# A change to a kernel

A Trainium2 kernel in Tile. Each change is traced through the code before it is run; then its result is given, and at the end why.

## The inputs

From the reference program:

~~~python
D_MODEL = 1024
BATCH = 1
SEQ = 256
DEPTH = 2
GRID_W = 64
BLOCK = 128
EPS = 1e-6
RET_HEADS = 4
RET_DIM = 64
RET_W = RET_HEADS * RET_DIM
LRU_BLOCKS = 4
LRU_BLOCK_DIM = 64
LRU_W = LRU_BLOCKS * LRU_BLOCK_DIM
LRU_CONV = 4
LRU_C = 8.0
ATT_HEADS = 8
ATT_KV_HEADS = 2
ATT_GROUP = ATT_HEADS // ATT_KV_HEADS
ATT_DIM = 64
ATT_W = ATT_HEADS * ATT_DIM
KV_W = ATT_KV_HEADS * ATT_DIM
ROPE_BASE = 10000.0
MIX_W = RET_W + LRU_W + ATT_W
IN_W = 4 * RET_W + 2 * LRU_W + ATT_W + 2 * KV_W
PEER_HEADS = 8
PEER_KEYS = 128
PEER_EXPERTS = PEER_KEYS * PEER_KEYS
PEER_HALF = 128
PEER_QDIM = 2 * PEER_HALF
PEER_TOPK = 16
PEER_CHUNK = 128
kernel_name = "hybrid_ret_lru_gqa_peer_encoder"
_drawn_inputs = setup_inputs
def setup_inputs(seed: int = 0) -> dict:
    key = jax.random.key(seed)
    ks = jax.random.split(key, 24)
    L, D = DEPTH, D_MODEL
    f32 = jnp.float32
    nrm = lambda k, shape, s: jax.random.normal(k, shape, f32) * s
    x = nrm(ks[0], (BATCH, SEQ, D), 1.0)
    ln1_w = 1.0 + nrm(ks[1], (L, D), 0.01)
    w_in = nrm(ks[2], (L, D, IN_W), D ** -0.5)
    base = jnp.log(1.0 - 2.0 ** (-5.0 - jnp.arange(RET_HEADS, dtype=f32)))
    ret_log_decay = base[None, None, :] * (1.0 + nrm(ks[3], (L, 2, RET_HEADS), 0.05))
    ret_gn_w = 1.0 + nrm(ks[4], (L, RET_W), 0.01)
    lru_conv_w = nrm(ks[5], (L, LRU_CONV, LRU_W), LRU_CONV ** -0.5)
    lru_conv_b = nrm(ks[6], (L, LRU_W), 0.01)
    lru_gate_w = nrm(ks[7], (L, 2, 2, LRU_BLOCKS, LRU_BLOCK_DIM, LRU_BLOCK_DIM), LRU_BLOCK_DIM ** -0.5)
    lru_gate_b = nrm(ks[8], (L, 2, 2, LRU_W), 0.01)
    a_c = jax.random.uniform(ks[9], (L, 2, LRU_W), f32, 0.9, 0.999)
    a0 = a_c ** (1.0 / LRU_C)
    lru_lambda = jnp.log(a0) - jnp.log1p(-a0)
    attn_q_norm = 1.0 + nrm(ks[10], (L, ATT_DIM), 0.01)
    attn_k_norm = 1.0 + nrm(ks[11], (L, ATT_DIM), 0.01)
    w_out = nrm(ks[12], (L, MIX_W, D), (2.0 * MIX_W) ** -0.5)
    ln2_w = 1.0 + nrm(ks[13], (L, D), 0.01)
    peer_wq = nrm(ks[14], (L, D, PEER_HEADS * PEER_QDIM), D ** -0.5)
    peer_keys = nrm(ks[15], (L, PEER_HEADS, 2, PEER_KEYS, PEER_HALF), PEER_HALF ** -0.5)
    peer_u = nrm(ks[16], (L, PEER_EXPERTS, D), D ** -0.5)
    peer_v = nrm(ks[17], (L, PEER_EXPERTS, D), D ** -0.5)
    lnf_w = 1.0 + nrm(ks[18], (D,), 0.01)
    return {"x": x, "ln1_w": ln1_w, "w_in": w_in, "ret_log_decay": ret_log_decay,
            "ret_gn_w": ret_gn_w, "lru_conv_w": lru_conv_w, "lru_conv_b": lru_conv_b,
            "lru_gate_w": lru_gate_w, "lru_gate_b": lru_gate_b, "lru_lambda": lru_lambda,
            "attn_q_norm": attn_q_norm, "attn_k_norm": attn_k_norm, "w_out": w_out,
            "ln2_w": ln2_w, "peer_wq": peer_wq, "peer_keys": peer_keys, "peer_u": peer_u,
            "peer_v": peer_v, "lnf_w": lnf_w}
def setup_inputs(seed=0):
    import zlib
    import numpy as np
    out = dict(_drawn_inputs(seed))
    spreads = {}
    factors = {'ln1_w': 7.085,
     'ret_gn_w': 8.0,
     'lru_gate_b': 8.0,
     'attn_q_norm': 8.0,
     'attn_k_norm': 8.0,
     'ln2_w': 8.0,
     'peer_wq': 2.716,
     'peer_keys': 2.721,
     'peer_u': 3.024,
     'peer_v': 2.724,
     'lnf_w': 5.813}
    for name, (base, spread) in spreads.items():
        noise = np.random.default_rng([zlib.crc32(name.encode()), seed]).standard_normal(out[name].shape)
        drawn = base * np.exp(spread * noise) if base else spread * noise
        out[name] = __import__('jax').numpy.asarray(drawn.astype(out[name].dtype))
    for name, factor in factors.items():
        out[name] = (out[name] * factor).astype(out[name].dtype)
    return out
~~~

## The kernel

This version passes the check below.

~~~python
from contextlib import ExitStack
import numpy as np
import concourse.bass as bass
import concourse.tile as tile
from concourse import mybir
from concourse._compat import with_exitstack
F32 = mybir.dt.float32
F32R = mybir.dt.float32r
F16 = mybir.dt.float16
U32 = mybir.dt.uint32
AF = mybir.ActivationFunctionType
ALU = mybir.AluOpType
AX = mybir.AxisListType
PSUM = bass.MemoryType.PSUM
P = 128
D = 1024
T = 256
NT = 2
DEPTH = 2
EPS = 1e-6
ND = D // P
RH = 4
HD = 64
NK = 128
PH = 8
TOPK = 16
MUL, ADD, SUB, POW, EQ = ALU.mult, ALU.add, ALU.subtract, ALU.pow, ALU.is_equal
BIG = 3.0e38
GC = 0.7978845608028654
GA = 0.044715
GS = 2.0 ** 14
SW = 64
CG = 105
NR = 11
NROW = D + 2 * HD + 256 + 2 * RH
TAIL = 4
HL = 4
RAW = 4
WP0, WP1 = "VG", "G"
UP0, UP1, UP2, VP2, VP3, VP4 = "G", "G", "V", "V", "GVV", "V"
WA = 72
TB = 8
B_H0, B_H1, B_Y0 = 2.2, 1.9, 1.8
LAG = 8.0
def constants():
    f = np.float32
    ident = np.eye(P, dtype=f)
    t = np.arange(T, dtype=f)
    lin = np.linspace(0.0, 1.0, HD // 2, dtype=f)
    ret_inv = (f(1.0) / np.power(f(10000.0), lin, dtype=f)).astype(f)
    ang = (t[:, None] * ret_inv[None, :]).astype(f)
    ang = np.concatenate([ang, ang], -1)
    rc, rs = np.cos(ang).astype(f), np.sin(ang).astype(f)
    rs[:, :32] *= -1
    n = HD // 4
    ax_inv = np.power(f(10000.0), (-np.arange(n, dtype=f) / f(n)).astype(f), dtype=f)
    rows = (np.arange(T) // 64).astype(f)
    cols = (np.arange(T) % 64).astype(f)
    ar = (rows[:, None] * ax_inv[None]).astype(f)
    ac = (cols[:, None] * ax_inv[None]).astype(f)
    aa = np.concatenate([ar, ar, ac, ac], -1)
    acs, asn = np.cos(aa).astype(f), np.sin(aa).astype(f)
    asn[:, 0:16] *= -1
    asn[:, 32:48] *= -1
    rope = np.stack([rc, rs, acs, asn], 1).reshape(NT, P, 4, HD).transpose(1, 0, 2, 3)
    j = np.arange(T)[:, None]
    i = np.arange(T)[None, :]
    mn = np.stack([np.maximum(i - j, 0), np.maximum(j - i, 0)], 0).astype(f)
    mn = mn.reshape(2, NT, P, T).transpose(2, 0, 1, 3)
    iota = np.broadcast_to(np.arange(P, dtype=f), (P, P))
    return {
        "c_ident": np.ascontiguousarray(ident),
        "c_rope": np.ascontiguousarray(rope),
        "c_mn": np.ascontiguousarray(mn),
        "c_iota": np.ascontiguousarray(iota),
    }
class Side:
    def __init__(self):
        self.q = []
        self.debt = 0.0
    def add(self, gen):
        self.q.append(gen)
    def adv(self, us):
        self.debt += us
        while self.q and self.debt > 0:
            try:
                self.debt -= next(self.q[0])
            except StopIteration:
                self.q.pop(0)
        if not self.q:
            self.debt = 0.0
    def flush(self):
        self.adv(1e9)
@with_exitstack
def trunk(ctx, tc, x, rows, lru_col, lru_gw, w_in, w_out, ln2_w, peer_wq, peer_kt, peer_ut, peer_v, lnf_w,
          c_ident, c_rope, c_mn, c_iota, out, layers=DEPTH, do_peer=True):
    nc = tc.nc
    V, A, G, TE = nc.vector, nc.scalar, nc.gpsimd, nc.tensor
    cp = ctx.enter_context(tc.tile_pool(name="cp", bufs=1))
    sp = ctx.enter_context(tc.tile_pool(name="sp", bufs=2))
    ps = ctx.enter_context(tc.tile_pool(name="ps", bufs=2, space=PSUM))
    side = Side()
    def acc_tile():
        return ps.tile([P, 512], F32, tag="acc", bufs=4, name="acc")
    def tr_tile():
        return ps.tile([P, 512], F32, tag="tr", bufs=2, name="tr")
    def hd_tile():
        return ps.tile([P, 512], F32, tag="hd", bufs=2, name="hd")
    def raw_tile():
        return sp.tile([P, D], F32, tag="raw", bufs=RAW, name="raw")
    def hl_tiles():
        return (sp.tile([P, D], F32R, tag="hi", bufs=HL, name="hi"),
                sp.tile([P, D], F32R, tag="lo", bufs=HL, name="lo"))
    def eng(pattern, a):
        return G if pattern[a % len(pattern)] == "G" else V
    def split(src, hi, lo, lo_eng=None):
        A.activation(hi, src, AF.Copy)
        (lo_eng or V).tensor_sub(lo, src, hi.bitcast(F32))
    mhalf = cp.tile([P, 32], F32, name="mhalf")
    V.memset(mhalf, -0.5)
    warm = cp.tile([P, 1], F32, name="warm")
    A.activation(warm, mhalf[:, :1], AF.Square)
    xs = cp.tile([P, NT, D], F32, name="xs")
    for tt in range(NT):
        nc.sync.dma_start(xs[:, tt], x[0, tt * P:(tt + 1) * P])
    ident = cp.tile([P, P], F32, name="ident")
    rope = cp.tile([P, NT, 4, HD], F32, name="rope")
    iota = cp.tile([P, P], F32, name="iota")
    pcol = cp.tile([P, 2, DEPTH * NR], F32, name="pcol")
    marks = {}
    seen = [None]
    def mark(i):
        marks[i.ins.engine] = i.ins
    def later():
        st = ExitStack()
        for i in marks.values():
            st.enter_context(tc.issue_after(i))
        return st
    def norm_rows(wrow, tt, xn, add=None):
        st = sp.tile([P, 3], F32, tag="nst", bufs=4, name="nst")
        sq = sp.tile([P, 512], F16, tag="junk", bufs=1, name="junk")
        hs = [slice(hf * 512, (hf + 1) * 512) for hf in range(2)]
        for hf, o in enumerate(hs):
            if add is not None:
                V.tensor_add(xs[:, tt, o], xs[:, tt, o], add[hf])
            A.activation(sq, xs[:, tt, o], AF.Square, scale=1.0 / 32, accum_out=st[:, hf:hf + 1])
        with tc.issue_after(seen[0]) if tt else ExitStack():
            V.tensor_mul(xn[:, hs[0]], xs[:, tt, hs[0]], wrow[:, hs[0]])
        sm = V.tensor_scalar(st[:, 2:3], st[:, 0:1], st[:, 1:2], EPS, op0=ADD, op1=ADD)
        rs = sp.tile([P, 1], F32, tag="nrs", bufs=4, name="nrs")
        mark(G.tensor_tensor(rs, st[:, 2:3], mhalf[:, :1], op=POW))
        seen[0] = sm.ins
        with tc.issue_after(sm.ins):
            V.tensor_mul(xn[:, hs[1]], xs[:, tt, hs[1]], wrow[:, hs[1]])
        for o in hs:
            V.tensor_scalar(xn[:, o], xn[:, o], rs, None, op0=MUL)
            yield o
    def norm_T(wb, hiT, loT, tt, add=None):
        xn = raw_tile()
        for o in norm_rows(wb, tt, xn, add):
            pt = tr_tile()
            for k in range(4):
                c = o.start + k * P
                TE.transpose(pt[:, k * P:(k + 1) * P], xn[:, c:c + P], ident)
            pv = pt.rearrange("p (k t) -> p k t", k=4)
            c = o.start // P
            o3 = (slice(None), slice(c, c + 4), slice(tt * P, (tt + 1) * P))
            mark(A.activation(hiT[o3], pv, AF.Copy))
            mark(V.tensor_sub(loT[o3], pv, hiT[o3].bitcast(F32)))
    def three(o, lh, ll, rh, rl, first, last, skip=False):
        TE.matmul(o, lh, rh, start=first, stop=False, skip_group_check=skip)
        TE.matmul(o, lh, rl, start=False, stop=False, skip_group_check=skip)
        TE.matmul(o, ll, rh, start=False, stop=last, skip_group_check=skip)
    hT = cp.tile([P, ND, T], F32R, name="hT")
    lT = cp.tile([P, ND, T], F32R, name="lT")
    iotT = cp.tile([P, P, TB], F16, name="iotT")
    hgb = cp.tile([P, 2, DEPTH, 4], F32, name="hgb")
    c2 = cp.tile([P, 2, DEPTH, 2], F32, name="c2")
    def setup():
        V.tensor_copy(iotT, iota.unsqueeze(2).to_broadcast([P, P, TB]))
        NL = 2 * DEPTH * 2
        lam = cp.tile([P, 2, DEPTH, 2], F32, name="lam")
        for l in range(DEPTH):
            V.tensor_copy(lam[:, :, l], pcol[:, :, l * NR + 9:l * NR + 11])
            V.tensor_scalar(hgb[:, :, l], pcol[:, :, l * NR + 5:l * NR + 9], 0.5, None, op0=MUL)
        lamf = lam.rearrange("p a b c -> p (a b c)")
        lt = [cp.tile([P, NL], F32, name=f"lt{i}") for i in range(5)]
        V.scalar_tensor_tensor(lt[0], lamf, -1.0, lamf, op0=MUL, op1=ALU.max)
        A.activation(lt[1], lt[0], AF.Exp, scale=-1.0)
        V.tensor_scalar(lt[2], lt[1], 2.0, None, op0=ADD)
        V.reciprocal(lt[2], lt[2])
        V.tensor_mul(lt[1], lt[1], lt[2])
        V.tensor_mul(lt[2], lt[1], lt[1])
        V.memset(lt[3], 1.0 / 15.0)
        for c in (13, 11, 9, 7, 5, 3, 1):
            V.tensor_mul(lt[3], lt[3], lt[2])
            V.tensor_scalar(lt[3], lt[3], 1.0 / c, None, op0=ADD)
        V.scalar_tensor_tensor(lt[3], lt[3], 2.0, lt[1], op0=MUL, op1=MUL)
        V.tensor_scalar(lt[4], lamf, -1.0, 0.0, op0=MUL, op1=ALU.max)
        V.tensor_add(lt[3], lt[3], lt[4])
        V.tensor_scalar(c2.rearrange("p a b c -> p (a b c)"), lt[3], 2.0, None, op0=MUL)
    def mix(l, mp, ms):
        mixH = mp.tile([P, ND, T], F32R, name="mixH")
        mixL = mp.tile([P, ND, T], F32R, name="mixL")
        row = mp.tile([P, NROW], F32, name="row")
        gwt = mp.tile([P, 2, 4, P], F32, name="gwt")
        mnt = mp.tile([P, 2, NT, T], F32, tag="hh", name="mnt")
        for hf in range(2):
            o = slice(hf * 512, (hf + 1) * 512)
            nc.scalar.dma_start(row[:, o], rows[l:l + 1, o].to_broadcast([P, 512]))
        if l == 0:
            nc.scalar.dma_start(ident, c_ident)
        qkw = row[:, D:D + 2 * HD].rearrange("p (q e) -> p q e", q=2)
        gnw = row[:, D + 128:D + 384]
        lg = row[:, D + 384:D + 392]
        for tt in range(NT):
            norm_T(row[:, :D], hT, lT, tt, None if l == 0 else pend[tt])
        dec = mp.tile([P, RH, NT, T], F32, name="dec")
        acw = mp.tile([P, NT, 2, HD], F32, name="acw")
        asw = mp.tile([P, NT, 2, HD], F32, name="asw")
        def tables():
            if l == 0:
                nc.scalar.dma_start(pcol, lru_col)
            nc.scalar.dma_start(row[:, D:], rows[l:l + 1, D:].to_broadcast([P, NROW - D]))
            nc.scalar.dma_start(gwt, lru_gw[l])
            nc.scalar.dma_start(mnt, c_mn)
            if l == 0:
                nc.scalar.dma_start(rope, c_rope)
                nc.scalar.dma_start(iota, c_iota)
            with later():
                if l == 0:
                    setup()
                qk4 = qkw.rearrange("p q (r s e) -> p q r s e", r=2, s=2)
                for tt in range(NT):
                    G.tensor_mul(acw[:, tt], qkw, rope[:, tt, 2].unsqueeze(1).to_broadcast([P, 2, HD]))
                    as4 = asw[:, tt].rearrange("p q (r s e) -> p q r s e", r=2, s=2)
                    rs4 = rope[:, tt, 3].rearrange("p (r s e) -> p r s e", r=2, s=2)
                    for s in range(2):
                        G.tensor_mul(as4[:, :, :, s], qk4[:, :, :, 1 - s],
                                     rs4[:, :, s].unsqueeze(1).to_broadcast([P, 2, 2, 16]))
                V.tensor_scalar(gnw, gnw, 0.5, None, op0=MUL)
                for h in range(RH):
                    tmp = ms.tile([P, NT, T], F32, tag="aro", name="dtmp")
                    fw, bw = lg[:, h:h + 1], lg[:, RH + h:RH + h + 1]
                    V.tensor_scalar(tmp, mnt[:, 1], bw, None, op0=MUL)
                    V.scalar_tensor_tensor(tmp, mnt[:, 0], fw, tmp, op0=MUL, op1=ADD)
                    A.activation(dec[:, h], tmp, AF.Exp)
        xpad = mp.tile([P, 2, T + 4], F32, name="xpad")
        gb = mp.tile([P, 2, T], F32, name="gb")
        V.memset(xpad, 0.0)
        pl = [acc_tile() for _ in range(2)]
        for d2 in range(ND // 2):
            raw = raw_tile()
            nc.sync.dma_start(raw.rearrange("p (k c) -> p k c", k=2),
                              w_in[l, d2 * 2 * P:(d2 + 1) * 2 * P, 1024:1536].rearrange("(k p) c -> p k c", p=P))
            hi, lo = hl_tiles()
            split(raw, hi, lo, G if d2 % 2 and l else V)
            if d2 == 1:
                tables()
            for k in range(2):
                d = d2 * 2 + k
                for c in range(4):
                    s = slice(k * 512 + c * P, k * 512 + (c + 1) * P)
                    three(pl[c // 2][:, (c % 2) * T:(c % 2 + 1) * T], hi[:, s], lo[:, s], hT[:, d], lT[:, d],
                          d == 0 and c % 2 == 0, d == ND - 1, skip=True)
        A.activation(xpad[:, :, 2:2 + T], pl[0].rearrange("p (c t) -> p c t", c=2), AF.Copy)
        V.tensor_copy(gb, pl[1].rearrange("p (c t) -> p c t", c=2))
        def lru():
            xc = mp.tile([P, 2, T], F32, tag="xc", name="xc")
            for ct in range(2):
                w = lambda j: pcol[:, ct, l * NR + j:l * NR + j + 1]
                V.tensor_scalar(xc[:, ct], xpad[:, ct, 0:T], w(0), w(4), op0=MUL, op1=ADD)
                for j in range(1, 4):
                    V.scalar_tensor_tensor(xc[:, ct], xpad[:, ct, j:j + T], w(j), xc[:, ct], op0=MUL, op1=ADD)
                yield 1.6
            th = mp.tile([P, 2, 2, 2, T], F32, name="th")
            for ct in range(2):
                for dr in range(2):
                    pg = hd_tile()
                    for g in range(2):
                        TE.matmul(pg[:, g * T:(g + 1) * T], gwt[:, ct, dr * 2 + g], xc[:, ct],
                                  start=g == 0, stop=True, skip_group_check=True)
                    for g in range(2):
                        A.activation(th[:, g, dr, ct], pg[:, g * T:(g + 1) * T], AF.Tanh, scale=0.5,
                                     bias=hgb[:, ct, l, dr * 2 + g:dr * 2 + g + 1])
                    yield 0.5
            tm = mp.tile([P, 2, 2, T], F32, tag="tm", name="tm")
            for ct in range(2):
                for dr in range(2):
                    A.activation(tm[:, dr, ct], th[:, 0, dr, ct], AF.Tanh, scale=c2[:, ct, l, dr:dr + 1],
                                 bias=c2[:, ct, l, dr:dr + 1])
            yield 0.5
            rr = mp.tile([P, 2, 2, T], F32, tag="rr", name="rr")
            V.tensor_scalar(rr, tm, 1.0, None, op0=ADD)
            V.reciprocal(rr, rr)
            yield 1.5
            sq = mp.tile([P, 2, 2, T], F32, tag="lsq", name="lsq")
            A.activation(sq, tm, AF.Sqrt)
            aa = tm
            for dr in range(2):
                V.scalar_tensor_tensor(th[:, 1, dr], th[:, 1, dr], 1.0, xc, op0=ADD, op1=MUL)
            yield 1.2
            V.tensor_mul(th[:, 1], th[:, 1], rr)
            V.tensor_scalar(aa, rr, 2.0, -1.0, op0=MUL, op1=ADD)
            yield 1.8
            V.tensor_mul(th[:, 1], th[:, 1], sq)
            yield 1.2
            hh = mp.tile([P, 2, 2, T], F32, tag="hh", name="hh")
            for ct in range(2):
                V.tensor_tensor_scan(hh[:, 0, ct], aa[:, 0, ct], th[:, 1, 0, ct], 0.0, op0=MUL, op1=ADD)
                V.tensor_tensor_scan(hh[:, 1, ct][:, ::-1], aa[:, 1, ct][:, ::-1], th[:, 1, 1, ct][:, ::-1], 0.0,
                                     op0=MUL, op1=ADD)
                yield 0.8
            u = mp.tile([P, 2, T], F32, tag="gu", name="gu")
            A.activation(u, gb, AF.Square)
            V.tensor_scalar(u, u, GC * GA, GC, op0=MUL, op1=ADD)
            G.tensor_mul(u, u, gb)
            A.activation(u, u, AF.Tanh)
            V.scalar_tensor_tensor(u, u, 1.0, gb, op0=ADD, op1=MUL)
            yield 1.0
            V.tensor_add(hh[:, 0], hh[:, 0], hh[:, 1])
            V.scalar_tensor_tensor(u, u, 0.5, hh[:, 0], op0=MUL, op1=MUL)
            split(u, mixH[:, 2:4], mixL[:, 2:4])
            yield 1.8
        side.add(lru())
        pa = [[acc_tile() for _ in range(2)] for _ in range(NT)]
        for d in range(ND):
            raw = raw_tile()
            nc.sync.dma_start(raw[:, :768], w_in[l, d * P:(d + 1) * P, 1536:2304])
            hi, lo = hl_tiles()
            split(raw[:, :768], hi[:, :768], lo[:, :768], G)
            for tt in range(NT):
                t = slice(tt * P, (tt + 1) * P)
                three(pa[tt][0], hT[:, d, t], lT[:, d, t], hi[:, :512], lo[:, :512], d == 0, d == ND - 1)
                three(pa[tt][1][:, :256], hT[:, d, t], lT[:, d, t], hi[:, 512:768], lo[:, 512:768],
                      d == 0, d == ND - 1)
            side.adv(1.5)
        qk = mp.tile([P, NT, 10, HD], F32, name="qk")
        vt = mp.tile([P, NT, P], F32, name="vt")
        for tt in range(NT):
            A.activation(qk[:, tt, 0:8], pa[tt][0].rearrange("p (h e) -> p h e", e=HD), AF.Copy)
            A.activation(qk[:, tt, 8:10], pa[tt][1][:, 0:128].rearrange("p (h e) -> p h e", e=HD), AF.Copy)
            V.tensor_copy(vt[:, tt], pa[tt][1][:, 128:256])
        qT = mp.tile([P, 4, T], F32, name="qT")
        kT = mp.tile([P, 2, T], F32, name="kT")
        srq = mp.tile([P, NT, 10], F32, name="srq")
        pr = mp.tile([P, NT, 8, T], F32, name="pr")
        def att():
            for tt in range(NT):
                sqt = ms.tile([P, 10, HD], F32, tag="art", name="asq")
                A.activation(sqt, qk[:, tt], AF.Square)
                ss = ms.tile([P, 10], F32, tag="ass", name="ass")
                V.tensor_reduce(ss, sqt, axis=AX.X, op=ADD)
                V.tensor_scalar(ss, ss, 1.0 / HD, EPS, op0=MUL, op1=ADD)
                G.tensor_tensor(srq[:, tt], ss, mhalf[:, :10], op=POW)
                ro = ms.tile([P, 10, HD], F32, tag="aro", name="aro")
                rt = ms.tile([P, 10, HD], F32, tag="art", name="art")
                for a, b, w in ((0, 8, 0), (8, 10, 1)):
                    V.tensor_mul(ro[:, a:b], qk[:, tt, a:b],
                                 acw[:, tt, w].unsqueeze(1).to_broadcast([P, b - a, HD]))
                    x5 = qk[:, tt, a:b].rearrange("p h (r s e) -> p h r s e", r=2, s=2)
                    r5 = rt[:, a:b].rearrange("p h (r s e) -> p h r s e", r=2, s=2)
                    s5 = asw[:, tt, w].rearrange("p (r s e) -> p r s e", r=2, s=2)
                    for s in range(2):
                        V.tensor_mul(r5[:, :, :, s], x5[:, :, :, 1 - s],
                                     s5[:, :, s].unsqueeze(1).to_broadcast([P, b - a, 2, 16]))
                yield 2.5
                V.tensor_add(ro, ro, rt)
                k2 = ms.tile([P, 2, 2, HD], F32, tag="k2", name="k2")
                for o in range(2):
                    V.tensor_mul(k2[:, :, o], ro[:, 8:10], srq[:, tt, 8:10].unsqueeze(2).to_broadcast([P, 2, HD]))
                V.tensor_scalar(srq[:, tt], srq[:, tt], HD ** -0.5, None, op0=MUL)
                t = slice(tt * P, (tt + 1) * P)
                pt = tr_tile()
                for c in range(4):
                    TE.transpose(pt[:, c * P:(c + 1) * P], ro[:, 2 * c:2 * c + 2].rearrange("p h e -> p (h e)"), ident)
                V.tensor_copy(qT[:, :, t], pt.rearrange("p (c t) -> p c t", c=4))
                pt = tr_tile()
                for c in range(2):
                    TE.transpose(pt[:, c * P:(c + 1) * P], k2[:, c].rearrange("p o e -> p (o e)"), ident)
                V.tensor_copy(kT[:, :, t], pt[:, :2 * P].rearrange("p (c t) -> p c t", c=2))
                yield 2.5
            sm = mp.tile([P, NT, 8, 4], F32, name="sm")
            for tt in range(NT):
                for c2_ in range(2):
                    pe = [hd_tile(), hd_tile()]
                    for cc in range(2):
                        for o in range(2):
                            q = o * 64
                            TE.matmul(pe[o][:, cc * T:(cc + 1) * T],
                                      qT[q:q + 64, 2 * c2_ + cc, tt * P:(tt + 1) * P], kT[q:q + 64, c2_, :],
                                      start=cc == 0, stop=True, skip_group_check=True)
                    for o in range(2):
                        hs = slice(4 * c2_ + o, 4 * c2_ + o + 3, 2)
                        V.tensor_reduce(sm[:, tt, hs, 0:1], pe[o].rearrange("p (o t) -> p o t", o=2), axis=AX.X,
                                        op=ALU.max)
                        V.scalar_tensor_tensor(sm[:, tt, hs, 1], sm[:, tt, hs, 0], -1.0, srq[:, tt, hs],
                                               op0=MUL, op1=MUL)
                        for cc in range(2):
                            h = 4 * c2_ + 2 * cc + o
                            A.activation(pr[:, tt, h], pe[o][:, cc * T:(cc + 1) * T], AF.Exp,
                                         scale=srq[:, tt, h:h + 1], bias=sm[:, tt, h, 1:2],
                                         accum_out=sm[:, tt, h, 2:3])
                        V.reciprocal(sm[:, tt, hs, 3], sm[:, tt, hs, 2])
                        for cc in range(2):
                            h = 4 * c2_ + 2 * cc + o
                            V.tensor_scalar(pr[:, tt, h], pr[:, tt, h], sm[:, tt, h, 3:4], None, op0=MUL)
                        yield 1.5
            for c in range(4):
                pT = ms.tile([P, 2, NT, T], F32, tag="pT", name="pT")
                for o in range(2):
                    pt = tr_tile()
                    for jt in range(NT):
                        for it in range(NT):
                            TE.transpose(pt[:, (jt * 2 + it) * P:(jt * 2 + it + 1) * P],
                                         pr[:, it, 2 * c + o, jt * P:(jt + 1) * P], ident)
                    (A.copy if o else V.tensor_copy)(pT[:, o], pt.rearrange("p (j t) -> p j t", j=2))
                po = hd_tile()
                g = (c // 2) * HD
                for jt in range(NT):
                    for o in range(2):
                        TE.matmul(po[o * HD:(o + 1) * HD, :T], vt[:, jt, g:g + HD], pT[:, o, jt],
                                  start=jt == 0, stop=jt == 1)
                split(po[:, :T], mixH[:, 4 + c], mixL[:, 4 + c])
                yield 1.2
        side.add(att())
        pr4 = [[acc_tile() for _ in range(2)] for _ in range(NT)]
        for d in range(ND):
            raw = raw_tile()
            nc.sync.dma_start(raw, w_in[l, d * P:(d + 1) * P, 0:1024])
            hi, lo = hl_tiles()
            split(raw, hi, lo, G)
            for tt in range(NT):
                t = slice(tt * P, (tt + 1) * P)
                for hf in range(2):
                    o = slice(hf * 512, (hf + 1) * 512)
                    three(pr4[tt][hf], hT[:, d, t], lT[:, d, t], hi[:, o], lo[:, o], d == 0, d == ND - 1)
            side.adv(1.5)
        rqk = mp.tile([P, NT, 8, HD], F32, tag="rr", name="rqk")
        rv = mp.tile([P, NT, 256], F32, tag="lsq", name="rv")
        rg = mp.tile([P, NT, 256], F32, tag="gu", name="rg")
        for tt in range(NT):
            A.activation(rqk[:, tt], pr4[tt][0].rearrange("p (h e) -> p h e", e=HD), AF.Copy)
            V.tensor_copy(rg[:, tt], pr4[tt][1][:, 256:512])
            A.activation(rv[:, tt], pr4[tt][1][:, 0:256], AF.Copy)
        def ret():
            rT = mp.tile([P, 4, T], F32, tag="tm", name="rT")
            gg = mp.tile([P, NT, 256], F32, tag="xc", name="gg")
            for tt in range(NT):
                ro = ms.tile([P, 8, HD], F32, tag="aro", name="rro")
                rt = ms.tile([P, 8, HD], F32, tag="art", name="rrt")
                V.tensor_mul(ro, rqk[:, tt], rope[:, tt, 0].unsqueeze(1).to_broadcast([P, 8, HD]))
                for s in range(2):
                    a, b = slice(s * 32, s * 32 + 32), slice((1 - s) * 32, (1 - s) * 32 + 32)
                    V.tensor_mul(rt[:, :, a], rqk[:, tt, :, b],
                                 rope[:, tt, 1, a].unsqueeze(1).to_broadcast([P, 8, 32]))
                V.tensor_add(ro, ro, rt)
                pt = tr_tile()
                for c in range(4):
                    TE.transpose(pt[:, c * P:(c + 1) * P], ro[:, 2 * c:2 * c + 2].rearrange("p h e -> p (h e)"), ident)
                A.activation(rT[:, :, tt * P:(tt + 1) * P], pt.rearrange("p (c t) -> p c t", c=4), AF.Copy)
                A.activation(gg[:, tt], rg[:, tt], AF.Tanh, scale=0.5)
                yield 2.5
            for tt in range(NT):
                V.scalar_tensor_tensor(gg[:, tt], gg[:, tt], 1.0, rg[:, tt], op0=ADD, op1=MUL)
                V.tensor_mul(gg[:, tt], gg[:, tt], gnw)
            yield 1.2
            sd = dec
            for h in range(RH):
                q = (h % 2) * 64
                pp = hd_tile()
                for jt in range(NT):
                    TE.matmul(pp[:, jt * T:(jt + 1) * T], rT[q:q + 64, 2 + h // 2, jt * P:(jt + 1) * P],
                              rT[q:q + 64, h // 2, :], start=jt == 0, stop=True, skip_group_check=True)
                V.scalar_tensor_tensor(sd[:, h], pp.rearrange("p (j t) -> p j t", j=2), HD ** -0.5, dec[:, h],
                                       op0=MUL, op1=MUL)
                yield 0.7
            oT = ms.tile([P, 2, T], F32, tag="k2", name="oT")
            for c in range(2):
                po = hd_tile()
                for jt in range(NT):
                    for o in range(2):
                        h = (2 * c + o) * HD
                        TE.matmul(po[o * HD:(o + 1) * HD, :T], rv[:, jt, h:h + HD], sd[:, 2 * c + o, jt],
                                  start=jt == 0, stop=jt == 1)
                A.activation(oT[:, c], po[:, :T], AF.Copy)
                yield 0.3
            for it in range(NT):
                po = tr_tile()
                for c in range(2):
                    TE.transpose(po[:, c * P:(c + 1) * P], oT[:, c, it * P:(it + 1) * P], ident)
                sqt = ms.tile([P, RH, HD], F32, tag="rsq", name="rsq")
                ov = po[:, :256].rearrange("p (h e) -> p h e", e=HD)
                A.activation(sqt, ov, AF.Square)
                ss = ms.tile([P, 2, RH], F32, tag="rss", name="rss")
                V.tensor_reduce(ss[:, 0], sqt, axis=AX.X, op=ADD)
                V.tensor_scalar(ss[:, 0], ss[:, 0], 1.0 / HD, EPS, op0=MUL, op1=ADD)
                G.tensor_tensor(ss[:, 1], ss[:, 0], mhalf[:, :RH], op=POW)
                V.tensor_mul(sqt, ov, ss[:, 1].unsqueeze(2).to_broadcast([P, RH, HD]))
                V.tensor_mul(sqt, sqt, gg[:, it].rearrange("p (h e) -> p h e", e=HD))
                pt = hd_tile()
                for c in range(2):
                    TE.transpose(pt[:, c * P:(c + 1) * P], sqt[:, 2 * c:2 * c + 2].rearrange("p h e -> p (h e)"), ident)
                pv = pt[:, :2 * P].rearrange("p (c t) -> p c t", c=2)
                t = slice(it * P, (it + 1) * P)
                split(pv, mixH[:, 0:2, t], mixL[:, 0:2, t])
                yield 1.5
        side.add(ret())
        side.flush()
        pw = [[acc_tile() for _ in range(2)] for _ in range(NT)]
        order = (2, 3, 4, 5, 6, 7, 0, 1)
        wb = raw_tile()
        nc.scalar.dma_start(wb, ln2_w[l:l + 1].to_broadcast([P, D]))
        ws = {}
        def wout(n, tts):
            c = order[n]
            if n not in ws:
                raw = raw_tile()
                nc.sync.dma_start(raw, w_out[l, c * P:(c + 1) * P])
                ws[n] = hl_tiles()
                split(raw, *ws[n], G if n % 2 else V)
            hi, lo = ws[n]
            for tt in tts:
                t = slice(tt * P, (tt + 1) * P)
                for hf in range(2):
                    o = slice(hf * 512, (hf + 1) * 512)
                    three(pw[tt][hf], mixH[:, c, t], mixL[:, c, t], hi[:, o], lo[:, o], n == 0, n == ND - 1)
        for n in range(ND - TAIL):
            wout(n, (0, 1))
        for tt in range(NT):
            for n in range(ND - TAIL, ND):
                wout(n, (tt,))
            norm_T(wb, hT, lT, tt, pw[tt])
    def peer(l, pp):
        Gt = pp.tile([P, CG, T], F32, name="Gt")
        Gf = Gt.rearrange("p a t -> p (a t)")
        ga = pp.tile([P, 3, NT, PH, TOPK], F32, name="ga")
        fvs = pp.tile([P, NT, PH, TOPK], F32, name="fvs")
        gT = pp.tile([P, 4, T], F16, name="gT")
        end = [CG * T]
        def early(n):
            end[0] -= n
            assert end[0] >= SW * T
            return Gf[:, end[0]:end[0] + n]
        tmp = []
        for _ in range(2):
            tmp.append(dict(sv=early(64), si=early(64).bitcast(U32), sif=early(64), cand=early(512),
                            fi=early(32).bitcast(U32), ij=early(64).bitcast(U32), ijf=early(64), eq=early(512)))
        scs = early(16 * NK * 2).rearrange("p (n k e) -> p n k e", n=NT, k=16)
        qs = early(1024).rearrange("p (k t) -> p k t", k=4)
        keyT = early(2048).rearrange("p (k n) -> p k n", k=16)
        assert end[0] >= SW * T
        nc.scalar.dma_start(keyT.rearrange("p k n -> p (k n)"), peer_kt[l])
        tog = [0]
        def topk(tt, b):
            t_ = tmp[tog[0] % 2]
            tog[0] += 1
            sv = t_["sv"].rearrange("p (k e) -> p k e", k=4)
            si = t_["si"].rearrange("p (k e) -> p k e", k=4)
            sif = t_["sif"].rearrange("p (k e) -> p k e", k=4)
            for k in range(4):
                s = scs[:, tt, b * 4 + k]
                V.max(out=sv[:, k, 0:8], in_=s)
                V.max_index(out=si[:, k, 0:8], in_max=sv[:, k, 0:8], in_values=s)
                V.match_replace(out=s, in_to_replace=sv[:, k, 0:8], in_values=s, imm_value=-BIG)
                V.max(out=sv[:, k, 8:16], in_=s)
                V.max_index(out=si[:, k, 8:16], in_max=sv[:, k, 8:16], in_values=s)
                yield 1.0
            V.tensor_copy(sif, si)
            cand = t_["cand"].rearrange("p (h a b) -> p h a b", h=2, a=TOPK)
            hs = slice(b * 2, b * 2 + 2)
            sv4 = sv.rearrange("p (h z) e -> p h z e", h=2)
            V.tensor_tensor(cand, sv4[:, :, 0].unsqueeze(3).to_broadcast([P, 2, TOPK, TOPK]),
                            sv4[:, :, 1].unsqueeze(2).to_broadcast([P, 2, TOPK, TOPK]), op=ADD)
            fi = t_["fi"].rearrange("p (h k) -> p h k", h=2)
            for h in range(2):
                cf = cand[:, h].rearrange("p a b -> p (a b)")
                fv = fvs[:, tt, b * 2 + h]
                V.max(out=fv[:, 0:8], in_=cf)
                V.max_index(out=fi[:, h, 0:8], in_max=fv[:, 0:8], in_values=cf)
                V.match_replace(out=cf, in_to_replace=fv[:, 0:8], in_values=cf, imm_value=-BIG)
                V.max(out=fv[:, 8:16], in_=cf)
                V.max_index(out=fi[:, h, 8:16], in_max=fv[:, 8:16], in_values=cf)
                yield 2.0
            ij = t_["ij"].rearrange("p (z h k) -> p z h k", z=2, h=2)
            ijf = t_["ijf"].rearrange("p (z h k) -> p z h k", z=2, h=2)
            V.tensor_scalar(ij[:, 0], fi, 4, None, op0=ALU.logical_shift_right)
            V.tensor_scalar(ij[:, 1], fi, 15, None, op0=ALU.bitwise_and)
            V.tensor_copy(ijf, ij)
            sif4 = sif.rearrange("p (h z) e -> p h z e", h=2)
            eq = t_["eq"].rearrange("p (h k i) -> p h k i", h=2, k=TOPK)
            for z in range(2):
                V.tensor_tensor(eq, ijf[:, z].unsqueeze(3).to_broadcast([P, 2, TOPK, TOPK]),
                                iota[:, :TOPK].unsqueeze(1).unsqueeze(1).to_broadcast([P, 2, TOPK, TOPK]), op=EQ)
                V.tensor_mul(eq, eq, sif4[:, :, z].unsqueeze(2).to_broadcast([P, 2, TOPK, TOPK]))
                V.tensor_reduce(ga[:, z, tt, hs], eq, axis=AX.X, op=ADD)
                yield 2.0
        def gates():
            ge = pp.tile([P, NT, PH, TOPK], F32, tag="ge", bufs=1, name="ge")
            gs = pp.tile([P, NT, PH], F32, tag="gs", bufs=1, name="gs")
            for tt in range(NT):
                V.tensor_sub(ge[:, tt], fvs[:, tt], fvs[:, tt, :, 0:1].to_broadcast([P, PH, TOPK]))
            yield LAG
            with tc.issue_after(at[0].ins):
                A.activation(ge, ge, AF.Exp)
            V.tensor_reduce(gs, ge, axis=AX.X, op=ADD)
            V.reciprocal(gs, gs)
            for tt in range(NT):
                V.tensor_mul(ga[:, 2, tt], ge[:, tt], gs[:, tt].unsqueeze(2).to_broadcast([P, PH, TOPK]))
            yield 4.0
        def turn():
            for z in range(3):
                pt = hd_tile()
                for tt in range(NT):
                    TE.transpose(pt[:, tt * P:(tt + 1) * P], ga[:, z, tt].rearrange("p h k -> p (h k)"), ident)
                if z < 2:
                    V.tensor_copy(gT[:, z], pt[:, :T])
                else:
                    V.tensor_scalar(gT[:, 2], pt[:, :T], GS, None, op0=MUL)
                    V.scalar_tensor_tensor(gT[:, 3], pt[:, :T], GS, gT[:, 2], op0=MUL, op1=SUB)
                yield 0.5
        sa = Side()
        for b in range(4):
            pq = [acc_tile() for _ in range(2)]
            for d2 in range(4):
                raw = raw_tile()
                nc.sync.dma_start(raw.rearrange("p (k c) -> p k c", k=2),
                                  peer_wq[l, d2 * 2 * P:(d2 + 1) * 2 * P, b * 512:(b + 1) * 512]
                                  .rearrange("(k p) c -> p k c", p=P))
                hi, lo = hl_tiles()
                split(raw, hi, lo, eng(WP0 if b == 0 else WP1, d2))
                for k in range(2):
                    d = d2 * 2 + k
                    for c in range(4):
                        s = slice(k * 512 + c * P, k * 512 + (c + 1) * P)
                        o = pq[c // 2][:, (c % 2) * T:(c % 2 + 1) * T]
                        first, last = d == 0 and c % 2 == 0, d == ND - 1
                        three(o, hi[:, s], lo[:, s], hT[:, d], lT[:, d], first, last, skip=True)
                sa.adv(2.4)
            for c in range(2):
                A.activation(qs[:, 2 * c:2 * c + 2], pq[c].rearrange("p (k t) -> p k t", k=2), AF.Copy)
            for tt in (1, 0):
                pt = hd_tile()
                for k in range(4):
                    TE.matmul(pt[:, k * NK:(k + 1) * NK], qs[:, k, tt * P:(tt + 1) * P], keyT[:, b * 4 + k],
                              start=k == 0, stop=True, skip_group_check=True)
                A.activation(scs[:, tt, b * 4:b * 4 + 4], pt.rearrange("p (k n) -> p k n", k=4), AF.Copy)
            sa.add(topk(1, b))
        def wbuild(a0):
            segs = []
            a = a0
            while a < a0 + SW:
                n = min(a0 + SW - a, CG - a % CG)
                segs.append((a - a0, n, a % CG))
                a += n
            for t0 in range(0, T, TB):
                t = slice(t0, t0 + TB)
                ob = pp.tile([P, P, TB], F16, tag="ob", bufs=2, name="ob")
                oe = pp.tile([P, SW, TB], F16, tag="oe", bufs=2, name="oe")
                oa = []
                V.tensor_tensor(ob, iotT, gT[:, 1, t].unsqueeze(1).to_broadcast([P, P, TB]), op=EQ)
                V.tensor_tensor(oe, iotT[:, a0:a0 + SW],
                                gT[:, 0, t].unsqueeze(1).to_broadcast([P, SW, TB]), op=EQ)
                for z in range(2):
                    o = pp.tile([P, SW, TB], F16, tag="oa", bufs=4, name="oa")
                    oa.append(o)
                    V.tensor_mul(o, oe, gT[:, 2 + z, t].unsqueeze(1).to_broadcast([P, SW, TB]))
                yield 1.55
                pt = hd_tile() if t0 // TB % 2 else tr_tile()
                for k in range(TB):
                    for z in range(2):
                        TE.matmul(pt[:, k * SW:(k + 1) * SW], ob[:, :, k], oa[z][:, :, k],
                                  start=k == 0 and z == 0, stop=z == 1, skip_group_check=True)
                pv = pt.rearrange("p (k a) -> p a k", a=SW)
                for o, n, slot in segs:
                    g = Gt[:, slot:slot + n, t]
                    V.scalar_tensor_tensor(g, pv[:, o:o + n], 1.0 / GS, g, op0=MUL, op1=MUL)
                yield 0.65
        py = [[acc_tile() for _ in range(2)] for _ in range(NT)]
        uT = {}
        at = [None]
        def u_prep(a):
            raw = raw_tile()
            nc.sync.dma_start(raw, peer_ut[l, a])
            hi, lo = hl_tiles()
            split(raw, hi, lo, eng(UP0 if a < SW else UP1 if a < CG else UP2, a))
            uT[a] = hi, lo
        def hid(a):
            hi, lo = uT.pop(a)
            ph = tr_tile() if a % 2 else hd_tile()
            for d in range(ND):
                o = slice(d * P, (d + 1) * P)
                three(ph[:, :T], hi[:, o], lo[:, o], hT[:, d], lT[:, d], d == 0, d == ND - 1)
            at[0] = A.activation(Gt[:, a % CG], ph[:, :T], AF.Gelu_apprx_tanh)
        vs = {}
        def v_prep(a):
            raw = raw_tile()
            nc.sync.dma_start(raw, peer_v[l, a * P:(a + 1) * P])
            hi, lo = hl_tiles()
            split(raw, hi, lo, eng(VP2 if a < NK - CG else VP3 if a < SW else VP4, a))
            vs[a] = hi, lo
        pq4 = {}
        def p_split(a):
            ph = pp.tile([P, T], F32R, tag="ph", bufs=3, name="ph")
            pl = pp.tile([P, T], F32R, tag="pl", bufs=3, name="pl")
            split(Gt[:, a % CG], ph, pl)
            pq4[a] = ph, pl
        def ymm(a, tts=(0, 1)):
            vh, vl = vs[a]
            ph, pl = pq4[a]
            for tt in tts:
                t = slice(tt * P, (tt + 1) * P)
                for hf in range(2):
                    o = slice(hf * 512, (hf + 1) * 512)
                    three(py[tt][hf], ph[:, t], pl[:, t], vh[:, o], vl[:, o], a == 0, a == NK - 1)
        for b in range(4):
            sa.add(topk(0, b))
        sa.add(gates())
        sa.add(turn())
        def hid_step(a):
            if a + 1 < NK:
                u_prep(a + 1)
            hid(a)
        def y_step(a):
            if a + 1 < NK:
                v_prep(a + 1)
            if (a + 2) % SW > 1 and a + 2 < NK:
                p_split(a + 2)
            ymm(a)
        def y_first(a):
            p_split(a)
            p_split(a + 1)
        u_prep(0)
        for a in range(CG):
            if a == WA:
                sa.flush()
                sa.add(wbuild(0))
            hid_step(a)
            sa.adv(B_H0 if a < WA else B_H1)
        sa.flush()
        v_prep(0)
        y_first(0)
        for a in range(SW):
            y_step(a)
            if CG + a < NK:
                hid_step(CG + a)
                if CG + a == NK - 1:
                    sa.add(wbuild(SW))
            else:
                sa.adv(B_Y0)
        sa.flush()
        y_first(SW)
        for a in range(SW, NK - TAIL):
            y_step(a)
        for a in range(NK - TAIL, NK):
            if a + 1 < NK:
                v_prep(a + 1)
                if a + 2 < NK:
                    p_split(a + 2)
        for tt in range(NT):
            for a in range(NK - TAIL, NK):
                ymm(a, (tt,))
        pend[:] = py
    pend = []
    for l in range(layers):
        with tc.tile_pool(name=f"mp{l}", bufs=1) as mp, tc.tile_pool(name=f"ms{l}", bufs=2) as ms:
            mix(l, mp, ms)
        if do_peer:
            with tc.tile_pool(name=f"pp{l}", bufs=1) as pp:
                peer(l, pp)
    wb = raw_tile()
    nc.scalar.dma_start(wb, lnf_w.unsqueeze(0).to_broadcast([P, D]))
    for tt in range(NT):
        xn = raw_tile()
        for o in norm_rows(wb, tt, xn, pend[tt] if do_peer else None):
            nc.sync.dma_start(out[0, tt * P:(tt + 1) * P, o], xn[:, o])
_INS = ["x", "rows", "lru_col", "lru_gw", "w_in", "w_out", "ln2_w", "peer_wq", "peer_kt", "peer_ut", "peer_v", "lnf_w"]
def lay(inputs):
    a = {n: np.asarray(v) for n, v in inputs.items()}
    flat = lambda n: a[n].reshape(DEPTH, -1)
    a["rows"] = np.concatenate([flat(n) for n in ("ln1_w", "attn_q_norm", "attn_k_norm", "ret_gn_w", "ret_log_decay")], 1)
    col = np.concatenate([a["lru_conv_w"], a["lru_conv_b"][:, None], a["lru_gate_b"].reshape(DEPTH, 4, 256),
                          a["lru_lambda"]], 1)
    a["lru_col"] = col.reshape(DEPTH, NR, 2, P).transpose(3, 2, 0, 1).reshape(P, 2, DEPTH * NR)
    gw = np.zeros((DEPTH, P, 2, 4, P), a["lru_gate_w"].dtype)
    src = a["lru_gate_w"].reshape(DEPTH, 4, 4, 64, 64)
    for n in range(4):
        q = (n % 2) * 64
        gw[:, q:q + 64, n // 2, :, q:q + 64] = src[:, :, n].transpose(0, 2, 1, 3)
    a["lru_gw"] = gw
    a["peer_kt"] = a["peer_keys"].transpose(0, 4, 1, 2, 3).reshape(DEPTH, P, 2 * PH * NK)
    a["peer_ut"] = a["peer_u"].reshape(DEPTH, NK, NK, ND, P).transpose(0, 1, 4, 3, 2).reshape(DEPTH, NK, P, D)
    every = {n: np.ascontiguousarray(a[n]) for n in _INS}
    every.update(constants())
    return every
def kernel(**inputs):
    import concourse.bacc as _bacc
    from concourse.bass_utils import run_bass_kernel_spmd as _run
    nc = _bacc.Bacc("TRN2", target_bir_lowering=False, num_devices=1)
    arrays, args = {}, []
    for name, a in lay(inputs).items():
        arrays[f"in_{name}_dram"] = a
        args.append(nc.dram_tensor(f"in_{name}_dram", a.shape, mybir.dt.from_np(a.dtype), kind="ExternalInput").ap())
    args.append(nc.dram_tensor("out_0_dram", (1, T, D), F32, kind="ExternalOutput").ap())
    with tile.TileContext(nc) as tc:
        trunk(tc, *args)
    r = _run(nc, [arrays], core_ids=[0])
    return r.results[0]["out_0_dram"]
~~~

## The check

Each version is built for the chip and then run in the instruction-level simulator with its race detector on. The run must end, and the outputs must be finite and agree with the reference within bounds. A version can fail by a data race, a semaphore race, a deadlock, NaN or inf, wrong values, a read of memory that it has not written, or a refusal by the build. The simulator fills memory that was never written with NaN and refuses most reads of bytes that still belong to an earlier tile. Tile gives a tile its slot at its first write; tiles of one tag take their slots in the order in which the code first writes them, while other ready work may be reordered; a deadlock over slots is found when the kernel is built.

## Change 1, to the kernel above

~~~diff
--- before.py
+++ after.py
@@ -38,9 +38,9 @@
 RAW = 4
 WP0, WP1 = "VG", "G"
 UP0, UP1, UP2, VP2, VP3, VP4 = "G", "G", "V", "V", "GVV", "V"
-WA = 72
+WA = 62
 TB = 8
-B_H0, B_H1, B_Y0 = 2.2, 1.9, 1.8
+B_H0, B_H1, B_Y0 = 1.25, 1.9, 1.8
 LAG = 8.0
 def constants():
     f = np.float32
@@ -540,7 +540,7 @@
         end = [CG * T]
         def early(n):
             end[0] -= n
-            assert end[0] >= SW * T
+            assert end[0] >= WA * T
             return Gf[:, end[0]:end[0] + n]
         tmp = []
         for _ in range(2):
@@ -549,7 +549,7 @@
         scs = early(16 * NK * 2).rearrange("p (n k e) -> p n k e", n=NT, k=16)
         qs = early(1024).rearrange("p (k t) -> p k t", k=4)
         keyT = early(2048).rearrange("p (k n) -> p k n", k=16)
-        assert end[0] >= SW * T
+        assert end[0] >= WA * T
         nc.scalar.dma_start(keyT.rearrange("p k n -> p (k n)"), peer_kt[l])
         tog = [0]
         def topk(tt, b):
~~~

### Trace

1. Hunks in order.
 - `WA` 72 -> 62: the index in peer's `for a in range(CG)` loop at which `sa.flush()` runs and `wbuild(0)` is queued. It touches `gT`, `Gt` and the tags ob/oe/oa/hd/tr.
 - `B_H0` 2.2 -> 1.25: side-work budget per hid step before `WA`.
 - `early`'s assert: floor `SW * T` -> `WA * T`.
 - The final assert: the same change.

2. Asserts. `CG * T` = 105*256 = 26880. One tmp dict is 64+64+64+512+32+64+64+512 = 1376, so two take 2752. `scs` takes 16*128*2 = 4096, `qs` 1024, `keyT` 2048; the sum is 9920. `end[0]` ends at 16960. The new floor is 62*256 = 15872 and the old was 16384, so both hold. No offsets move, and the lowest early byte is in slot 66 (16960/256 = 66.25). The build does not stop here.

3. Early temporaries against hid writes. `hid(a)` writes `Gt[:, a % CG]`; the first overlap is a = 66, on `keyT`. `keyT` and `qs` are read only in the b loop, which is traced before any hid. `scs` and the tmp sets (from slot 78.25 up) are read by the topk generators, all emitted by the flush at a = 62. Is any temporary overwritten before use? No: `if a == WA: sa.flush()` precedes a = 66.

4. `B_H0` = 1.25. A topk costs 4*1 + 2*2 + 2*2 = 12, and eight cost 96. The b loop has 12 advs of 2.4 with work queued, about 28.8. About 67 remains, plus gates 8+4 and turn 1.5, about 81 in all. Hid steps 0..61 give 62*1.25 = 77.5, and the flush emits the rest. `gates` needs `at[0]` to be set; advs in this loop follow `hid_step(a)`, so even the first finds hid(0)'s activation, and the flush finds hid(61)'s. This change only moves emission; `turn` still writes `gT` before `wbuild(0)` starts, since the queue is in order.

5. `wbuild(0)` from a = 62. `segs`: a = 0, n = min(64, 105) = 64, giving one segment (0, 64, 0). Each t0 block therefore does `g = Gt[:, 0:64, t]` and `V.scalar_tensor_tensor(g, pv[:, o:o + n], 1.0 / GS, g, op0=MUL, op1=MUL)`, reading and writing slots 0..63 in place. Are all of them written by then?

6. Run by hand. After the flush the queue is empty and `if not self.q: self.debt = 0.0` zeroes the debt. At a = 62, `wbuild(0)` is added and `hid_step(62)` runs `u_prep(63)` and then `hid(62)`, which writes slot 62. Since 62 < WA is false, `sa.adv(1.9)` runs. The first next emits `ob`, `oe` and `oa` and yields 1.55, so debt is 0.35, still positive. The second next emits the 16 matmuls and the scalar_tensor_tensor on `Gt[:, 0:64, 0:8]`, and yields 0.65; debt is -0.30. `hid(63)` is traced only at a = 63. So slot 63, columns 0:8, is read before its activation.

7. Does anything else write slot 63 beforehand? It covers elements 16128..16383 of `Gf`. The early regions start at 16960, so none covers it. No memset of `Gt` exists. `Gt` is allocated from `pp` and shares no storage name with the mix tiles, so those bytes hold either what the closed mp/ms pools left or nothing ever written. Tile orders by program order, so the later `hid(63)` becomes a write after this read and cannot supply it. In layer 0 the read is therefore of bytes that this tile never wrote.

8. Consequence if the read were let through. At a = 63 `A.activation(Gt[:, 63], ...)` overwrites all 256 columns, so tokens 0..7 of slot 63 lose their gate, and `p_split(63)` feeds ungated values to `ymm`. Middle block: t0 = 8 is emitted at a = 63 after `hid(63)`, hence complete. Last block: 32*2.2 = 70.4 over 1.9 per step needs about 38 steps, up to about a = 99, before 104; the later `sa.flush()` also covers it. Only t0 = 0 is damaged.

9. With the old value 72, slots 0..63 were all written before `wbuild(0)` was queued; 62 is below SW = 64, and the relaxed assert checks only the temporaries' floor.

10. Weighing. No race or slot cycle appears: the tracked dependencies order the accesses, only in the wrong sequence. The unwritten read in slot 63 is certain on every schedule, and comes before the ungated values reach the output. The forecast is a refused read of unwritten or stale bytes in the first wbuild multiply of layer 0.

Verdict before the run: it reads memory that it has not written, or goes out of bounds (chance of passing: 3 in 100).

### Result

The version read memory that it had not written, or went out of bounds.

~~~text
RuntimeError: Attempt to read data for sbuf tensor Gt_1241 (id: 181) accessed memory that's potentially conflicting with
  - rv_768 (line 440, id: 130)
~~~

## Trying a fix

Step 6 found this fault and step 7 its bytes: the refused tensor Gt_1241 is the `Gt` read there, and rv_768 (line 440) is a `mix` tile from the closed `mp` pool. A repair must start `wbuild(0)` no earlier than 64; `WA = SW` supplies exactly that.

~~~diff
--- before.py
+++ after.py
@@ -39,5 +39,5 @@
 WP0, WP1 = "VG", "G"
 UP0, UP1, UP2, VP2, VP3, VP4 = "G", "G", "V", "V", "GVV", "V"
-WA = 62
+WA = SW
 TB = 8
 B_H0, B_H1, B_Y0 = 1.25, 1.9, 1.8
~~~

At a = 64 `hid(63)` is already traced, so `Gt[:, 0:64, t]` is wholly written before the first multiply. The asserts' floor becomes 16384, below 16960, and the flush still precedes slot 66, the first temporary. `B_H0` = 1.25 gives 80 units before the flush, which emits any rest. The 70.4 units of `wbuild(0)` fit in the 41 steps left at 1.9. The remaining risk is a changed interleaving of slots or numerics, which seems small. Chance of passing: 95 in 100.

The patched version passed the check.

The run confirms that the refused read is gone; no chip ran the patched version. The patch cures the fault: `hid(63)` precedes the whole build. "must start `wbuild(0)` no earlier than 64" is false: with `WA = 63`, `hid_step(63)` still precedes `sa.adv`, by the code, untried. The patch gives up two trips of the earlier start, one needlessly, and the assert floor returns to 16384. No run tested `B_H0` alone.

## Why change 1 failed

The deciding rule comes from the code: a block of `wbuild(0)` multiplies `SW` = 64 slots in place, so hid steps 0 to 63 must be emitted before its first multiply. `WA = 72` protected these lines before the change. A chip would be harmed too (not run): the product is garbage, `hid(63)` then overwrites it, and ungated values enter `ymm`.

The trace in hindsight. Step 6 decided it: the debt of 0.35 lets the first multiply out before `hid(63)`. Steps 5 and 7 hold: they supply the span of 64 slots and exclude any other writer. The result settles step 7's open choice for the reported bytes: they held a closed pool's tile. The missing gates of step 8 are the same fault's later effect, which no run showed, and are absent from the patched version. That version still has the asserts at `WA * T`, now 16384, so the closing of the temporaries in steps 2 and 3 stands.

To carry over. When a change moves the trip at which queued side work starts, compare the slots that its first emitted block reads with the slots written by that trip, and run the debt counter by hand to see when the block is emitted.
